# A change to a kernel

A Trainium2 kernel in raw Bass. Each change is traced through the code before it is run; then its result is given, and at the end why.

## The inputs

From the reference program:

~~~python
D_MODEL = 1024
BATCH = 1
SEQ = 512
DEPTH = 2
GRID_W = 64
CTX_LEN = 256
N_MIXERS = 2
D_FF = 4 * D_MODEL
NORM_EPS = 1e-6
ROPE_THETA = 10000.0
DN_HEAD_DIM = 128
DN_HEADS = D_MODEL // DN_HEAD_DIM
DN_WIDTH = DN_HEADS * DN_HEAD_DIM
DN_PROJ = 4 * DN_WIDTH + 4 * DN_HEADS
DN_CONV_W = 5
DN_CHUNK = 64
DA_HEAD_DIM = 64
DA_HEADS = D_MODEL // (2 * DA_HEAD_DIM)
DA_V_DIM = 2 * DA_HEAD_DIM
DA_QK_WIDTH = DA_HEADS * 2 * DA_HEAD_DIM
DA_V_WIDTH = DA_HEADS * DA_V_DIM
DA_PROJ = 2 * DA_QK_WIDTH + DA_V_WIDTH
Q_BLOCK = 128
N_DN_LAYERS = (DEPTH + 1) // 2
N_DA_LAYERS = DEPTH // 2
kernel_name = 'hybrid_deltanet_diffattn_dit_block'
_drawn_inputs = setup_inputs
def setup_inputs(seed: int = 0) -> dict:
    key = jax.random.key(seed)
    ks = jax.random.split(key, 20)
    f32 = jnp.float32
    def normal(k, shape, scale):
        return jax.random.normal(k, shape, f32) * scale
    dt = jnp.exp(jax.random.uniform(ks[12], (N_DN_LAYERS, 2, DN_HEADS), f32,
                                    math.log(1e-3), math.log(1e-1)))
    return {
        'x': normal(ks[0], (BATCH, SEQ, D_MODEL), 1.0),
        'c': normal(ks[1], (BATCH, D_MODEL), 1.0),
        'ctx': normal(ks[2], (BATCH, CTX_LEN, D_MODEL), 1.0),
        'c_ctx': normal(ks[3], (D_MODEL,), 1.0),
        'ada_w': normal(ks[4], (DEPTH, D_MODEL, 6 * D_MODEL), 0.5 * D_MODEL ** -0.5),
        'ada_b': normal(ks[5], (DEPTH, 6 * D_MODEL), 0.02),
        'norm_w': 1.0 + normal(ks[6], (DEPTH, 2, D_MODEL), 0.02),
        'mlp_w1': normal(ks[7], (DEPTH, D_MODEL, D_FF), D_MODEL ** -0.5),
        'mlp_w2': normal(ks[8], (DEPTH, D_FF, D_MODEL), D_FF ** -0.5),
        'dn_w_in': normal(ks[9], (N_DN_LAYERS, D_MODEL, DN_PROJ), D_MODEL ** -0.5),
        'dn_conv': normal(ks[10], (N_DN_LAYERS, DN_CONV_W, 3 * DN_WIDTH), DN_CONV_W ** -0.5),
        'dn_a_log': jnp.log(jax.random.uniform(ks[11], (N_DN_LAYERS, 2, DN_HEADS), f32, 1.0, 16.0)),
        'dn_dt_bias': dt + jnp.log(-jnp.expm1(-dt)),
        'dn_out_norm': 1.0 + normal(ks[13], (N_DN_LAYERS, DN_HEAD_DIM), 0.02),
        'dn_w_out': normal(ks[14], (N_DN_LAYERS, DN_WIDTH, D_MODEL), DN_WIDTH ** -0.5),
        'da_w_qkv': normal(ks[15], (N_DA_LAYERS, D_MODEL, DA_PROJ), D_MODEL ** -0.5),
        'da_lambda': normal(ks[16], (N_DA_LAYERS, 4, DA_HEAD_DIM), 0.1),
        'da_subln': 1.0 + normal(ks[17], (N_DA_LAYERS, DA_V_DIM), 0.02),
        'da_w_out': normal(ks[18], (N_DA_LAYERS, DA_V_WIDTH, D_MODEL), DA_V_WIDTH ** -0.5),
        'final_norm': 1.0 + normal(ks[19], (D_MODEL,), 0.02),
    }
def setup_inputs(seed=0):
    import zlib
    import numpy as np
    out = dict(_drawn_inputs(seed))
    spreads = {}
    factors = {'norm_w': 3.962,
     'dn_out_norm': 8.0,
     'da_lambda': 4.396,
     'da_subln': 8.0,
     'final_norm': 2.842}
    for name, (base, spread) in spreads.items():
        noise = np.random.default_rng([zlib.crc32(name.encode()), seed]).standard_normal(out[name].shape)
        drawn = base * np.exp(spread * noise) if base else spread * noise
        out[name] = jnp.asarray(drawn.astype(out[name].dtype))
    for name, factor in factors.items():
        out[name] = (out[name] * factor).astype(out[name].dtype)
    return out
~~~

## The kernel

This version passes the check below. Parts that the changes do not touch are left out, as marked.

~~~python
from contextlib import ExitStack
import numpy as np
import concourse.bass as bass
from concourse import mybir
F32 = mybir.dt.float32
F32R = mybir.dt.float32r
ACT = mybir.ActivationFunctionType
ALU = mybir.AluOpType
AX_X = mybir.AxisListType.X
P = 128
D = 1024
KC = D // P
CTX, LAT = 256, 512
TOK = CTX + LAT
NT = TOK // P
HEADS = 8
SLOT = TOK + 4
# ... lines 18 to 20 left out
NM = 2 * NT
LATS, CTXS = slice(CTX, TOK), slice(0, CTX)
GROUPS = ((LATS, LAT, 0), (CTXS, CTX, 1))
S_DNIN, S_DNOUT, S_MLP0, S_QKV, S_DAOUT, S_MLP1, S_END = 0, 32, 40, 104, 128, 136, 200
ORDER = (tuple(range(NT)), (1, 0, 5, 4, 3, 2))
def off(c):
    return P * c + (4 if c >= 2 else 0)
def constants():
# ... lines 29 to 32 left out
        for level in range(LEVELS):
# ... lines 34 to 40 left out
    row, col = (n // 64).astype(np.float32), (n % 64).astype(np.float32)
# ... lines 42 to 45 left out
def build(nc, A):
    ctx = ExitStack()
    with ctx:
        top = [16512]
        nc_off = {}
        def at(name, shape, dt=F32, where=None):
            size = int(np.prod(shape[1:])) * 4
            if where is None:
                where = top[0]
                top[0] += (size + 31) // 32 * 32
            nc_off[name] = where
            t = nc.alloc_sbuf_tensor_at(name, shape, dt, offset=where)
            return t
        def sem(name):
            return ctx.enter_context(nc.semaphore(name))
        cst = at("cst", [P, 6, P])
        ident, ones = cst[:, 0, :], cst[:, 1, :]
# ... lines 63 to 68 stand in the diff
        vecT = at("vecT", [P, 3, P])
        mods = at("mods", [P, 2, 48, 2])
        wmod = at("wmod", [P, 4, KC, 2])
# ... lines 72 to 75 left out
        sc32 = at("sc32", [P, 4, 16])
        cT = at("cT", [P, KC, 2])
        eps, one = at("eps", [P, 1]), at("one", [P, 1])
# ... lines 79 to 85 left out
        top[0] = region_s + 12416
        adaw = [at(f"adaw{i}", [P, KC, P]) for i in range(2)]
        region_q = top[0]
        qkv = at("qkv", [P, 24, SLOT])
# ... lines 90 to 93 left out
        xin = at("xin", [P, NT, D], where=region_q)
        sqb = at("sqb", [P, KC, TOK], where=region_q + 24576)
        vecR = at("vecR", [P, 3, P], where=region_q + 49152)
        wgr = at("wgr", [P, KC, 32], where=region_q + 64000)
        wgh = at("wgh", [P, KC, 32], F32R, where=region_q + 65024)
# ... lines 99 to 122 stand in the diff
        mtmp = at("mtmp", [P, 2, TOK], where=region_q + 49152)
        msq = at("msq", [P, 2, TOK], where=region_q + 55296)
        qT = at("qT", [P, HEADS, LAT], where=region_q)
        kT = at("kT", [P, HEADS, TOK], where=region_q + 16384)
        vT = at("vT", [P, HEADS, TOK], where=region_q + 40960)
# ... lines 128 to 143 left out
        pb = [bank[:, i, :] for i in range(8)]
# ... lines 145 to 149 left out
        hi_done, lo_done, proj_done, drained = sem("hi_done"), sem("lo_done"), sem("proj_done"), sem("drained")
# ... lines 151 to 153 left out
        mod_ready = sem("mod_ready")
# ... lines 155 to 158 left out
        sc_all, xT_lat, xT_ctx = sem("sc_all"), sem("xT_lat"), sem("xT_ctx")
        o_sum = [sem(f"o_sum{d}") for d in range(2)]
        ga, gv, gp = sem("ga"), sem("gv"), sem("gp")
        xr_ready, conv_step, silu_done, z_ready, zs = sem("xr_ready"), sem("conv_step"), sem("silu_done"), sem("z_ready"), [sem(f"z_stored{i}") for i in range(2)]
        x_res = sem("x_res")
        relu_done, sq_done, hid_hi, hid_lo = sem("relu_done"), sem("sq_done"), sem("hid_hi"), sem("hid_lo")
        s_lvl, s_zin = sem("s_lvl"), sem("s_zin")
        l2_sq, l2_ss, l2_sd, l2_rc, qk_ready = sem("l2_sq"), sem("l2_ss"), sem("l2_sd"), sem("l2_rc"), sem("qk_ready")
        sc_ready, gu_ready, grow_ps, eg_ready = sem("sc_ready"), sem("gu_ready"), sem("grow_ps"), sem("eg_ready")
# ... lines 168 to 173 stand in the diff
        r_ready = [sem(f"r_ready{d}") for d in range(2)]
        nu_ps = [sem(f"nu_ps{d}") for d in range(2)]
        nu_ready = [sem(f"nu_ready{d}") for d in range(2)]
        o_ps = [sem(f"o_ps{d}") for d in range(2)]
        ds_ps = [sem(f"ds_ps{d}") for d in range(2)]
        s_new = [sem(f"s_new{d}") for d in range(2)]
        head_out = sem("head_out")
# ... lines 181 to 192 left out
        def row(t, i):
            return t[:, ds(i), :].rearrange("p a n -> p (a n)")
        def bc(ap, n):
            return ap.unsqueeze(2).broadcast_to([P, ap.shape[1], n])
        def over(ap, n):
            return ap.unsqueeze(1).broadcast_to([P, n, ap.shape[1]])
        def chunks(t, c0, n):
# ... lines 200 to 210 stand in the diff
        def gate(layer, part, o, v):
            return mods[:, layer, part * KC + o, v:v + 1]
        @block.sync
        def _(sp):
            sp.dma_start(cst[:, :, :], A["cst"].rearrange("p (a n) -> p a n", a=6)).then_inc(s_cst, 16)
            sp.dma_start(vecR[0:48, 0, :], A["ada_b"][0].rearrange("(r n) -> r n", n=P)).then_inc(s_vec, 16)
            sp.dma_start(vecR[48:96, 0, :], A["ada_b"][1].rearrange("(r n) -> r n", n=P)).then_inc(s_vec, 16)
            sp.dma_start(vecR[96:128, 0, :], A["norm_w"].rearrange("i j (r n) -> (i j r) n", n=P)).then_inc(s_vec, 16)
            sp.dma_start(vecR[0:120, 1, :], A["dn_conv"][0].rearrange("w (r n) -> (w r) n", n=P)).then_inc(s_vec, 16)
            sp.dma_start(vecR[120:128, 1, :], A["final_norm"].rearrange("(r n) -> r n", n=P)).then_inc(s_vec, 16)
            sp.dma_start(vecR[0:8, 2, :], A["c"][0].rearrange("(r n) -> r n", n=P)).then_inc(s_vec, 16)
            sp.dma_start(vecR[8:16, 2, :], A["c_ctx"].rearrange("(r n) -> r n", n=P)).then_inc(s_vec, 16)
            sp.dma_start(vecR[16:17, 2, :], A["dn_out_norm"]).then_inc(s_vec, 16)
# ... lines 224 to 253 left out
            with sp.Fori(1, 8) as b:
                dnin_loads(b)
            sp.wait_ge(proj_done, S_DNOUT)
# ... lines 257 to 266 stand in the diff
                for j in range(8):
                    if j < 4:
                        src = w1[:, :, ds(blk * 1024 + 256 * j, 256)]
                    else:
                        src = w2[:, ds(blk * 8, 8), 256 * (j - 4):256 * (j - 3)]
# ... lines 272 to 297 left out
            sp.wait_ge(s_out, 64)
        @block.gpsimd
        def _(pool):
# ... lines 301 to 306 left out
                pool.memset(xr[:, t, 774:776], 0.0).then_inc(pads, 1)
            for h in range(HEADS):
                pool.wait_ge(drained, 24 + h + 1)
# ... lines 310 to 335 stand in the diff
                act.wait_ge(s_raw[slot], nth)
                if not isinstance(s, int) or s >= 2:
                    act.wait_ge(proj_done, s - 1)
                act.activation(whi[par][:, :, :], raw[slot][:, :, par * P:(par + 1) * P], ACT.Copy).then_inc(hi_done, 1)
            def split_next(s, u):
                v = u + 1
                g = (s + 1 - (v % 2)) // 2 if isinstance(s, int) else None
                slot = (v // 2) % 2
                split(s + 1, slot, v % 2, (s - u) * 4 + 16 * (v // 4 + 1))
            def norm(nu_, pre=None):
# ... lines 346 to 365 left out
                for k in range(KC):
                    act.wait_ge(xn_ready, base + k + 1)
                    for cols, n, v in groups:
                        ins = act.activation(xn[:, k % 2, cols], xn[:, k % 2, cols], ACT.Identity,
                                             scale=wmod[:, nu_, k, v:v + 1], bias=gate(layer, part, k, v))
# ... lines 371 to 385 left out
            act.activation(gtmp[:, 2, :, :], gtmp[:, 1, :, :], ACT.Exp, scale=-1.0).then_inc(ga, 1)
            act.activation(sc32[:, 2, :], sc32[:, 0, :], ACT.Exp).then_inc(ga, 1)
            act.activation(gtmp[:, 3, :, :], gates[:, :, 16:32], ACT.Exp, scale=-1.0).then_inc(ga, 1)
            act.wait_ge(ga, 1)
            act.activation(gtmp[:, 2, :, :], gtmp[:, 2, :, :], ACT.Ln, bias=one[:, 0:1]).then_inc(ga, 1)
            act.wait_ge(gv, 10)
            act.activation(allsc[:, 1, :, :], allsc[:, 0, :, :], ACT.Exp).then_inc(ga, 1)
            act.activation(allsc[:, 2, :, :], gtmp[:, 0, :, :], ACT.Exp).then_inc(ga, 1)
            act.activation(allsc[:, 3, :, :].rearrange("p a b -> p (a b)"), pb[7][:, 96:192], ACT.Exp).then_inc(ga, 1)
            def silu_row(s, par):
                act.wait_ge(conv_step, 5 * s + 5)
                act.activation(row(qkv, s), cv[:, par, :], ACT.Silu).then_inc(silu_done, 1)
# ... lines 398 to 404 stand in the diff
                    if z:
                        if s >= 26:
                            act.wait_ge(zs[u % 2], 16 * ((s - 24) // 2))
                        act.activation(zst[:, u % 2, CTXS], pb[2 * (u % 2) + 1][:, 0:CTX], ACT.Silu)
                        act.activation(zst[:, u % 2, LATS], pb[2 * (u % 2)][:, :], ACT.Silu).then_inc(drained, 1)
# ... lines 410 to 414 left out
                    act.activation(xr[:, u % 2, 2:258], pb[2 * (u % 2) + 1][:, 0:CTX], ACT.Copy)
                    act.activation(xr[:, u % 2, 262:774], pb[2 * (u % 2)][:, :], ACT.Copy).then_inc(drained, 1)
            dnin(0, first=True)
            with act.Fori(1, 6) as b:
# ... lines 419 to 467 stand in the diff
                for i in range(2):
                    ins = act.activation(qkv[:, 8 + h, 384 * i:384 * (i + 1)], pb[2 * (h % 4) + i][:, 0:384], ACT.Ln, scale=1.0 / P, bias=eps[:, 0:1])
# ... lines 470 to 475 stand in the diff
            for u in range(8):
                split_next(S_DNOUT + u, u % 4)
            norm(1, pre=S_MLP0)
            def mlp(layer, blk, last=False):
# ... lines 480 to 526 left out
            def attend(h, first=False):
# ... lines 528 to 543 left out
                for t in range(4):
                    for m in range(2):
# ... lines 546 to 549 left out
                        act.activation(pr[:, t % 2, m, :].rearrange("p (a k) -> p a k", a=2), sps[m][:, :, 0:384], ACT.Exp,
                                       scale=0.125, bias=ast[:, 2 + m, t:t + 1],
# ... lines 552 to 579 left out
        def _(dve):
            def split(s, slot, par):
                dve.wait_ge(hi_done, s + 1)
                dve.tensor_tensor(wlo[par][:, :, :], raw[slot][:, :, par * P:(par + 1) * P], whi[par][:, :, :],
                                  ALU.subtract).then_inc(lo_done, 1)
            def split_next(s, u):
                split(s + 1, ((u + 1) // 2) % 2, (u + 1) % 2)
# ... lines 587 to 611 left out
            def take_mods(layer, c0, c1, bank_, first_tile, done):
                dve.wait_ge(ada_done, done)
                n = c1 - c0
                src = pb[bank_][:, 2 * c0:2 * c1].rearrange("p (c v) -> p c v", v=2)
                dve.tensor_tensor(mods[:, layer, c0:c1, :], src, bc(vecT[:, 0, 48 * layer + c0:48 * layer + c1], 2), ALU.add).then_inc(mod_ready, 1)
            def take_wmod(i, n_mod):
                layer, part = i // 2, 3 * (i % 2) + 1
                dve.wait_ge(mod_ready, n_mod)
# ... lines 620 to 625 stand in the diff
            dve.wait_ge(vec_ready, 2)
            for k in range(KC):
                dve.wait_ge(xin_t, k + 1)
# ... lines 629 to 631 left out
            dve.tensor_tensor(wgl[:, :, :], wgr[:, :, :], wgh[:, :, :], ALU.subtract).then_inc(wg_lo, 1)
# ... lines 633 to 648 left out
            link(dve.tensor_tensor(gtmp[:, 0, :, :].rearrange("p a b -> p (a b)"), pb[7][:, 96:192],
                                   allsc[:, 0, :, :].rearrange("p a b -> p (a b)"), ALU.subtract))
            dve.wait_ge(ga, 7)
            dve.tensor_scalar(allsc[:, 1, :, :], allsc[:, 1, :, :], -1.0, None, ALU.mult).then_inc(sc_all, 1)
# ... lines 653 to 659 stand in the diff
                    if not first or u >= 2:
                        dve.wait_ge(silu_done, s - 1)
                    dve.tensor_scalar(cv[:, u % 2, :], xr[:, u % 2, 0:SLOT], vecT[:, 1, ds(s)], None, ALU.mult).then_inc(conv_step, 1)
                    for w in range(1, 5):
                        dve.wait_ge(conv_step, 5 * s + w)
                        dve.scalar_tensor_tensor(cv[:, u % 2, :], xr[:, u % 2, w:w + SLOT], vecT[:, 1, ds(24 * w + s)], cv[:, u % 2, :],
                                                 op0=ALU.mult, op1=ALU.add).then_inc(conv_step, 1)
            dnin(0, first=True)
            with dve.Fori(1, 6) as b:
                dnin(b)
            dnin(6, z=True)
# ... lines 671 to 715 stand in the diff
                        dve.tensor_tensor(Pm[:, 3 * g:3 * g + 3, :], pb[g][:, 0:384].rearrange("p (c i) -> p c i", i=P),
                                          over(lvl[:, g // 2, level, :], 3), ALU.mult).then_inc(p_ready, 1)
# ... lines 718 to 729 stand in the diff
                for t in range(NT):
# ... lines 731 to 745 stand in the diff
                            dve.tensor_tensor(o, pb[4 * d + 2][:, 0:P], o, ALU.add).then_inc(o_sum[d], 1)
                        else:
                            dve.tensor_copy(o, pb[4 * d + 2][:, 0:P]).then_inc(o_sum[d], 1)
                            seen[c] = t
# ... lines 750 to 758 stand in the diff
            dve.wait_ge(s_zin, 16)
            for h in range(HEADS):
                r = qkv[:, 8 + h, 0:TOK]
                dve.wait_ge(f_rc, h + 1)
                dve.scalar_tensor_tensor(r, qkv[:, h, 0:TOK], vecT[:, 2, 16:17], r, op0=ALU.mult, op1=ALU.mult).then_inc(f_y1, 1)
                dve.wait_ge(f_y1, h + 1)
                dve.tensor_tensor(qkv[:, h, 0:TOK], r, zin[:, h, :], ALU.mult).then_inc(f_y, 1)
# ... lines 766 to 771 stand in the diff
                for i, (cols, n, v) in enumerate(groups):
                    x = xT[:, o, cols]
                    ins = dve.scalar_tensor_tensor(x, pb[2 * (u % 2) + i][:, 0:n], gate(layer, part, o, v), x, op0=ALU.mult, op1=ALU.add)
                ins.then_inc(drained, 1)
# ... lines 776 to 884 left out
        def _(pe):
# ... lines 886 to 914 left out
            for k in range(KC):
# ... lines 916 to 918 left out
                for t in range(NT):
                    dst = pb[2 * (k % 2) + 1][:, t * P:(t + 1) * P] if t < 2 else pb[2 * (k % 2)][:, (t - 2) * P:(t - 1) * P]
# ... lines 921 to 935 left out
            def dnin(b, first=False):
                for u in range(4):
                    s = 4 * b + u
                    matmul3(u, hh, hl, GROUPS, s)
                    if first and u == 0:
                        pe.wait_ge(gv, 6)
                        for d in range(2):
                            pe.matmul(pb[7][:, 48 * d:48 * (d + 1)], CUM[d], gdec[:, :, 8 * d:8 * d + 8], start=True, stop=True)
                        pe.matmul(pb[7][:, 96:192], ones, gdec[:, :, :], start=True, stop=True).then_inc(gp, 1)
                    ada(16 + s, u % 2, (s - u) * 8 + 16 * (u // 2 + 9), 6, 16 + s)
# ... lines 946 to 1026 stand in the diff
                    pe.wait_ge(f_sd, h - 3)
                for i in range(2):
                    ins = pe.matmul(pb[2 * (h % 4) + i][:, 0:384], ones, qkv[:, 8 + h, 384 * i:384 * (i + 1)], start=True, stop=True)
# ... lines 1030 to 1122 left out
~~~

## The check

Each version is built for the chip and then run in the instruction-level simulator with its race detector on. The run must end, and the outputs must be finite and agree with the reference within bounds. A version can fail by a data race, a semaphore race, a deadlock, NaN or inf, wrong values, a read of memory that it has not written, or a refusal by the build. The simulator fills memory that was never written with NaN and refuses most reads of bytes that still belong to an earlier tile.

## Change 1, to the kernel above

~~~diff
--- before.py
+++ after.py
@@ -63,6 +63,7 @@
         CUM = (cst[:, 2, :], cst[:, 3, :])
         STRICT = (cst[:, 4, :], cst[:, 5, :])
         xT = at("xT", [P, KC, TOK])
+        region_r = top[0]
         raw = [at(f"raw{i}", [P, KC, 2 * P]) for i in range(2)]
         whi = [at(f"whi{i}", [P, KC, P], F32R) for i in range(2)]
         wlo = [at(f"wlo{i}", [P, KC, P], F32R) for i in range(2)]
@@ -99,24 +100,29 @@
         wgl = at("wgl", [P, KC, 32], F32R, where=region_q + 66048)
         top[0] = region_h
         lvl = at("lvl", [P, 2, LEVELS, P])
-        Am = at("Am", [P, NM, P])
-        TU = at("TU", [P, 2, NM, P])
+        TU = at("TU", [P, 3, NM, P])
         Pm = at("Pm", [P, NM, P])
-        QKT = at("QKT", [P, NM, P])
-        qd = at("qd", [P, NM, P])
-        kN = at("kN", [P, NT, P])
-        vN = at("vN", [P, NT, P])
-        qS = at("qS", [P, SLOT])
-        kS = at("kS", [P, SLOT])
         vS = at("vS", [P, SLOT])
-        SC = at("SC", [P, 5, 2, NT])
-        St = [at(f"S{d}", [P, P]) for d in range(2)]
         rr = [at(f"rr{d}", [P, P]) for d in range(2)]
         nu = [at(f"nu{d}", [P, P]) for d in range(2)]
         nuk = [at(f"nuk{d}", [P, P]) for d in range(2)]
-        assert top[0] <= region_q, (top[0], region_q)
+        Am, QKT, qd, kN, vN, qS, kS, l2b = [], [], [], [], [], [], [], []
+        for i in range(2):
+            if i:
+                assert top[0] <= region_q, (top[0], region_q)
+                top[0] = region_r
+            Am.append(at(f"Am{i}", [P, NM, P]))
+            qd.append(at(f"qd{i}", [P, NM, P]))
+            QKT.append(at(f"QKT{i}", [P, NM, P]))
+            kN.append(at(f"kN{i}", [P, NT, P]))
+            vN.append(at(f"vN{i}", [P, NT, P]))
+            qS.append(at(f"qS{i}", [P, SLOT]))
+            kS.append(at(f"kS{i}", [P, SLOT]))
+            l2b.append(at(f"l2b{i}", [P, 2, SLOT], where=nc_off[f"Am{i}"]))
+        SC = [at(f"SC{i}", [P, 5, 2, NT]) for i in range(2)]
+        St = [at(f"S{d}", [P, P]) for d in range(2)]
+        assert top[0] <= region_r + 32768, top[0]
         OB = vS
-        l2b = at("l2b", [P, 2, SLOT], where=nc_off["QKT"])
         zin = at("zin", [P, HEADS, TOK], where=region_q + 16 * 4 * SLOT)
         hidh = at("hidh", [P, KC, TOK], F32R, where=region_q)
         hidl = at("hidl", [P, KC, TOK], F32R, where=region_q + 24576)
@@ -168,6 +174,7 @@
         x_ready, xm_ready, dec_ready, qd_ready = sem("x_ready"), sem("xm_ready"), sem("dec_ready"), sem("qd_ready")
         vs_ready, kv_t, kv_nat, kk_ps, qk_ps = sem("vs_ready"), sem("kv_t"), sem("kv_nat"), sem("kk_ps"), sem("qk_ps")
         am_step, qkt_step, tu_init = sem("am_step"), sem("qkt_step"), sem("tu_init")
+        qkt_mask = sem("qkt_mask")
         p_ps, p_ready, x_ps, tu_ready, ub_ready = sem("p_ps"), sem("p_ready"), sem("x_ps"), sem("tu_ready"), sem("ub_ready")
         s_init = sem("s_init")
         ks_ps = [sem(f"ks_ps{d}") for d in range(2)]
@@ -200,11 +207,12 @@
             return t[:, off(c0):off(c0) + n * P].rearrange("p (c i) -> p c i", i=P)
         def kview(w):
             return w.rearrange("(k p) n -> p k n", p=P)
-        def tu_ap(g, level):
+        def tu_ap(g, level, par):
             s, d = 1 << level, g // 2
+            u = (1 + par) * NM * P
             par_t, par_u = (0, 1) if d == 0 else (1, 0)
             return bass.AP(TU[:, 0, 0, :].tensor, 3 * g * P + par_t * s,
-                           [[2 * NM * P, P], [NM * P + (par_u - par_t) * s, 2], [2 * s, 3 * P // (2 * s)], [1, s]])
+                           [[3 * NM * P, P], [u + (par_u - par_t) * s, 2], [2 * s, 3 * P // (2 * s)], [1, s]])
         def half(ap, s, par):
             return ap.rearrange("p (b two c) -> p b two c", two=2, c=s)[:, :, par, :]
         norm_tokens = {0: GROUPS, 1: GROUPS, 2: GROUPS, 3: GROUPS[:1], 4: GROUPS[:1]}
@@ -257,10 +265,11 @@
             sp.dma_start(lvl[:, :, :, :], A["lvl"].rearrange("p (d l n) -> p d l n", d=2, l=LEVELS)).then_inc(s_lvl, 16)
             w_out = kview(A["dn_w_out"][0])
             g0 = S_DNOUT // 2
+            sp.wait_ge(head_out, 1 + HEADS)
+            sp.wait_ge(tu_init, HEADS)
             for j in range(4):
                 load_w(g0 + j, j % 2, w_out[:, :, 256 * j:256 * (j + 1)])
                 if j == 1:
-                    sp.wait_ge(head_out, HEADS)
                     sp.dma_start(zin[:, :, :], zdram.rearrange("h p n -> p h n")).then_inc(s_zin, 16)
             def mlp_loads(layer, blk, g0):
                 w1, w2 = kview(A["mlp_w1"][layer]), kview(A["mlp_w2"][layer])
@@ -310,26 +319,39 @@
                 pool.dma_start(zdram[h], zst[:, h % 2, :]).then_inc(zs[h % 2], 16)
             pool.wait_ge(zs[0], 64)
             pool.wait_ge(zs[1], 64)
-            def head_prep(n, first=False):
-                if first:
-                    pool.wait_ge(silu_done, 24)
-                    pool.wait_ge(sc_all, 1)
-                    pool.wait_ge(proj_done, S_DNOUT)
-                else:
-                    pool.wait_ge(head_out, n)
+            def head_rows(n, q):
                 pool.tensor_copy(vS[:, 0:SLOT], row(qkv, 16 + n)).then_inc(vs_ready, 1)
                 for k in range(5):
-                    i = pool.tensor_copy(SC[:, k, :, :],
+                    i = pool.tensor_copy(SC[q][:, k, :, :],
                                          allsc[:, k, :, :].rearrange("p c (d h) -> p d c h", d=2)[:, :, :, ds(n)].rearrange("p d c h -> p d (c h)"))
                 i.then_inc(sc_ready, 1)
                 for d in range(2):
                     g = gdec[:, :, ds(n + 8 * d)].rearrange("p c h -> p (c h)")
-                    pool.tensor_tensor(Pm[:, d * NT:(d + 1) * NT, :], over(CUM[d], NT), bc(g, P), ALU.mult).then_inc(gu_ready, 1)
-                pool.tensor_copy(TU[:, 0, :, :], over(ident, NM))
-                pool.tensor_copy(TU[:, 1, :, :], over(ident, NM)).then_inc(tu_init, 1)
-            head_prep(0, first=True)
-            with pool.Fori(1, HEADS) as n:
-                head_prep(n)
+                    pool.tensor_tensor(QKT[q][:, d * NT:(d + 1) * NT, :], over(CUM[d], NT), bc(g, P), ALU.mult).then_inc(gu_ready, 1)
+                pool.tensor_copy(TU[:, 1 + q, :, :], over(ident, NM))
+            def head_rest(n, q):
+                pool.tensor_tensor(TU[:, 0, :, :], over(ident, NM), over(ident, NM), ALU.mult).then_inc(tu_init, 1)
+                pool.wait_ge(qkt_step, 4 * n + 4)
+                for d in range(2):
+                    m = pool.tensor_tensor(QKT[q][:, NT * d:NT * (d + 1), :], QKT[q][:, NT * d:NT * (d + 1), :], over(CUM[d], NT), ALU.mult)
+                m.then_inc(qkt_mask, 1)
+            pool.wait_ge(silu_done, 24)
+            pool.wait_ge(sc_all, 1)
+            pool.wait_ge(proj_done, S_DNOUT)
+            head_rows(0, 0)
+            head_rest(0, 0)
+            def pair(i, last=False):
+                for q in range(2):
+                    n = 2 * i + q
+                    if last and q:
+                        break
+                    pool.wait_ge(head_out, 1 + n)
+                    head_rows(n + 1, 1 - q)
+                    pool.wait_ge(tu_ready, 28 * n + 28)
+                    head_rest(n + 1, 1 - q)
+            with pool.Fori(0, 3) as i:
+                pair(i)
+            pair(3, last=True)
         @block.scalar
         def _(act):
             def split(s, slot, par, nth):
@@ -398,7 +420,8 @@
             def dnin(b, first=False, z=False):
                 for u in range(4):
                     s = 4 * b + u
-                    split_next(s, u)
+                    if not (z and s == S_DNOUT - 1):
+                        split_next(s, u)
                     if not (first and u == 0) and not (z and s > 24):
                         silu_row(s - 1, (u + 1) % 2)
                     act.wait_ge(proj_done, s + 1)
@@ -419,49 +442,58 @@
                 dnin(b)
             dnin(6, z=True)
             dnin(7, z=True)
-            def head(n, first=False):
-                if first:
-                    act.wait_ge(vs_ready, 1)
-                else:
-                    act.wait_ge(head_out, n)
-                act.activation(l2b[:, 0, :], row(qkv, n), ACT.Square)
-                act.activation(l2b[:, 1, :], row(qkv, 8 + n), ACT.Square).then_inc(l2_sq, 1)
+            def prepare(n, q):
+                act.wait_ge(vs_ready, n + 1)
+                act.activation(l2b[q][:, 0, :], row(qkv, n), ACT.Square)
+                act.activation(l2b[q][:, 1, :], row(qkv, 8 + n), ACT.Square).then_inc(l2_sq, 1)
                 act.wait_ge(l2_ss, n + 1)
                 for i in range(4):
-                    ins = act.activation(l2b[:, i // 2, (i % 2) * 386:(i % 2 + 1) * 386], pb[i][:, 0:386], ACT.Ln, bias=eps[:, 0:1])
+                    ins = act.activation(l2b[q][:, i // 2, (i % 2) * 386:(i % 2 + 1) * 386], pb[4 + i][:, 0:386], ACT.Ln, bias=eps[:, 0:1])
                 ins.then_inc(l2_sd, 1)
                 act.wait_ge(l2_sd, n + 1)
-                act.activation(l2b[:, :, :], l2b[:, :, :], ACT.Exp, scale=-0.5).then_inc(l2_rc, 1)
+                act.activation(l2b[q][:, :, :], l2b[q][:, :, :], ACT.Exp, scale=-0.5).then_inc(l2_rc, 1)
                 act.wait_ge(qk_ready, 2 * n + 2)
                 for g in range(4):
                     act.wait_ge(x_ready, 4 * n + g + 1)
-                    act.activation(qd[:, 3 * g:3 * g + 3, :].rearrange("p c i -> p (c i)"), pb[4 + g][:, 0:384], ACT.Exp).then_inc(eg_ready, 1)
+                    act.activation(qd[q][:, 3 * g:3 * g + 3, :].rearrange("p c i -> p (c i)"), pb[4 + g][:, 0:384], ACT.Exp).then_inc(eg_ready, 1)
                 act.wait_ge(xm_ready, 2 * n + 1)
-                act.activation(QKT[:, :, :], QKT[:, :, :], ACT.Exp).then_inc(dec_ready, 1)
+                act.activation(QKT[q][:, :, :], QKT[q][:, :, :], ACT.Exp).then_inc(dec_ready, 1)
                 act.wait_ge(xm_ready, 2 * n + 2)
-                act.activation(Am[:, :, :], Am[:, :, :], ACT.Exp, scale=-1.0).then_inc(dec_ready, 1)
+                act.activation(Am[q][:, :, :], Am[q][:, :, :], ACT.Exp, scale=-1.0).then_inc(dec_ready, 1)
                 act.wait_ge(kv_t, n + 1)
                 for i in range(4):
-                    dst = (kN, vN)[i // 2][:, 3 * (i % 2):3 * (i % 2) + 3, :]
-                    ins = act.activation(dst.rearrange("p c i -> p (c i)"), pb[i][:, 0:384], ACT.Copy)
+                    dst = (kN, vN)[i // 2][q][:, 3 * (i % 2):3 * (i % 2) + 3, :]
+                    ins = act.activation(dst.rearrange("p c i -> p (c i)"), pb[4 + i][:, 0:384], ACT.Copy)
                 ins.then_inc(kv_nat, 1)
-                for g in range(4):
+            def recur(n, q):
+                def beta_rows(g):
                     act.wait_ge(tu_ready, 28 * n + 24 + g + 1)
                     for m in range(3 * g, 3 * g + 3):
-                        ins = act.activation(TU[:, 1, m, :], TU[:, 1, m, :], ACT.Copy, scale=SC[:, 4, m // NT, m % NT:m % NT + 1])
+                        ins = act.activation(TU[:, 1 + q, m, :], TU[:, 1 + q, m, :], ACT.Copy, scale=SC[q][:, 4, m // NT, m % NT:m % NT + 1])
                     ins.then_inc(ub_ready, 1)
+                beta_rows(0)
+                beta_rows(2)
                 for t in range(NT):
                     for d in range(2):
                         c = ORDER[d][t]
                         act.wait_ge(nu_ps[d], NT * n + t + 1)
+                        act.activation(nuk[d][:, :], pb[4 * d + 1][:, 0:P], ACT.Copy, scale=SC[q][:, 2, d, c:c + 1]).then_inc(nu_ready[d], 1)
                         act.activation(nu[d][:, :], pb[4 * d + 1][:, 0:P], ACT.Copy).then_inc(nu_ready[d], 1)
-                        act.activation(nuk[d][:, :], pb[4 * d + 1][:, 0:P], ACT.Copy, scale=SC[:, 2, d, c:c + 1]).then_inc(nu_ready[d], 1)
-            head(0, first=True)
-            with act.Fori(1, HEADS) as n:
-                head(n)
+                    if t < 2:
+                        beta_rows((3, 1)[t])
+            prepare(0, 0)
+            def pair(i, last=False):
+                prepare(2 * i + 1, 1)
+                recur(2 * i, 0)
+                if not last:
+                    prepare(2 * i + 2, 0)
+                recur(2 * i + 1, 1)
+            with act.Fori(0, 3) as i:
+                pair(i)
+            pair(3, last=True)
             for h in range(HEADS):
                 if h == 0:
-                    act.wait_ge(head_out, HEADS)
+                    act.wait_ge(head_out, 1 + HEADS)
                 act.activation(qkv[:, 8 + h, 0:TOK], qkv[:, h, 0:TOK], ACT.Square).then_inc(f_sq, 1)
             for h in range(HEADS):
                 act.wait_ge(f_ss, h + 1)
@@ -470,6 +502,7 @@
                 ins.then_inc(f_sd, 1)
                 act.wait_ge(f_sd, h + 1)
                 act.activation(qkv[:, 8 + h, 0:TOK], qkv[:, 8 + h, 0:TOK], ACT.Exp, scale=-0.5).then_inc(f_rc, 1)
+            split(S_DNOUT, 0, 0, 4 * S_DNOUT + 16)
             for h in range(HEADS):
                 act.wait_ge(f_y, h + 1)
                 act.activation(hh[:, h, :], qkv[:, h, 0:TOK], ACT.Copy).then_inc(y_hi, 1)
@@ -620,6 +653,7 @@
                 dve.scalar_tensor_tensor(wmod[:, i, :, :], mods[:, layer, part * KC:(part + 1) * KC, :], 1.0,
                                          bc(vecT[:, 0, 96 + 8 * i:104 + 8 * i], 2), op0=ALU.add, op1=ALU.mult).then_inc(a_mods, 1)
                 dve.wait_ge(a_mods, i + 1)
+            dve.memset(sc32[:, 3, 8:16], 0.0).then_inc(head_out, 1)
             dve.wait_ge(vec_t, 1)
             dve.tensor_copy(vecT[:, 0:2, :].rearrange("p a n -> p (a n)"), pb[7][:, 0:256])
             dve.tensor_copy(vecT[:, 2, 0:18], pb[7][:, 256:274]).then_inc(vec_ready, 2)
@@ -653,7 +687,8 @@
             def dnin(b, first=False, z=False):
                 for u in range(4):
                     s = 4 * b + u
-                    split_next(s, u)
+                    if not (z and s == S_DNOUT - 1):
+                        split_next(s, u)
                     if z:
                         continue
                     dve.wait_ge(drained, s + 1)
@@ -671,45 +706,42 @@
             dnin(7, z=True)
             take_mods(0, 16, 48, 6, 16, 48)
             take_wmod(1, 2)
-            def head(n, first=False):
-                dve.wait_ge(vs_ready, n + 1)
+            def unit_length(n, q):
                 dve.wait_ge(l2_rc, n + 1)
-                dve.scalar_tensor_tensor(qS[:, :], l2b[:, 0, :], float(P) ** -0.5, row(qkv, n), op0=ALU.mult, op1=ALU.mult).then_inc(qk_ready, 1)
-                dve.tensor_tensor(kS[:, :], l2b[:, 1, :], row(qkv, 8 + n), ALU.mult).then_inc(qk_ready, 1)
+                dve.scalar_tensor_tensor(qS[q][:, :], l2b[q][:, 0, :], float(P) ** -0.5, row(qkv, n), op0=ALU.mult, op1=ALU.mult).then_inc(qk_ready, 1)
+                dve.tensor_tensor(kS[q][:, :], l2b[q][:, 1, :], row(qkv, 8 + n), ALU.mult).then_inc(qk_ready, 1)
+            def exponents(n, q):
                 dve.wait_ge(sc_ready, n + 1)
+                dve.wait_ge(qk_ready, 2 * n + 2)
                 for g in range(4):
                     dve.wait_ge(grow_ps, 4 * n + g + 1)
-                    dve.tensor_tensor(Am[:, 3 * g:3 * g + 3, :], pb[4 + g][:, 0:384].rearrange("p (c i) -> p c i", i=P),
-                                      bc(SC[:, 0, g // 2, 3 * (g % 2):3 * (g % 2) + 3], P), ALU.subtract).then_inc(x_ready, 1)
+                    dve.tensor_tensor(Am[q][:, 3 * g:3 * g + 3, :], pb[4 + g][:, 0:384].rearrange("p (c i) -> p c i", i=P),
+                                      bc(SC[q][:, 0, g // 2, 3 * (g % 2):3 * (g % 2) + 3], P), ALU.subtract).then_inc(x_ready, 1)
                 dve.wait_ge(x_ready, 4 * n + 4)
-                dve.tensor_scalar(QKT[:, :, :], Am[:, :, :], 0.0, None, ALU.min).then_inc(xm_ready, 1)
+                dve.tensor_scalar(QKT[q][:, :, :], Am[q][:, :, :], 0.0, None, ALU.min).then_inc(xm_ready, 1)
                 dve.wait_ge(xm_ready, 2 * n + 1)
-                dve.tensor_scalar(Am[:, :, :], Am[:, :, :], 0.0, None, ALU.max).then_inc(xm_ready, 1)
-                dve.wait_ge(qk_ready, 2 * n + 2)
+                dve.tensor_scalar(Am[q][:, :, :], Am[q][:, :, :], 0.0, None, ALU.max).then_inc(xm_ready, 1)
+            def decayed_q(n, q):
                 dve.wait_ge(eg_ready, 4 * n + 4)
                 for d in range(2):
-                    dve.tensor_tensor(qd[:, NT * d:NT * d + 2, :], qd[:, NT * d:NT * d + 2, :], chunks(qS, 0, 2), ALU.mult)
-                    ins = dve.tensor_tensor(qd[:, NT * d + 2:NT * d + 6, :], qd[:, NT * d + 2:NT * d + 6, :], chunks(qS, 2, 4), ALU.mult)
+                    dve.tensor_tensor(qd[q][:, NT * d:NT * d + 2, :], qd[q][:, NT * d:NT * d + 2, :], chunks(qS[q], 0, 2), ALU.mult)
+                    ins = dve.tensor_tensor(qd[q][:, NT * d + 2:NT * d + 6, :], qd[q][:, NT * d + 2:NT * d + 6, :], chunks(qS[q], 2, 4), ALU.mult)
                 ins.then_inc(qd_ready, 1)
-                dve.wait_ge(kk_ps, n + 1)
-                dve.wait_ge(dec_ready, 2 * n + 2)
-                for g in range(4):
-                    dve.tensor_tensor(Am[:, 3 * g:3 * g + 3, :].rearrange("p c i -> p (c i)"), pb[4 + g % 2][:, 0:384],
-                                      Am[:, 3 * g:3 * g + 3, :].rearrange("p c i -> p (c i)"), ALU.mult).then_inc(am_step, 1)
+            def with_decay(n, q):
+                for buf, ps, b0, done in ((Am[q], kk_ps, 4, am_step), (QKT[q], qk_ps, 6, qkt_step)):
+                    dve.wait_ge(ps, n + 1)
+                    dve.wait_ge(dec_ready, 2 * n + 2)
+                    for g in range(4):
+                        x = buf[:, 3 * g:3 * g + 3, :].rearrange("p c i -> p (c i)")
+                        dve.tensor_tensor(x, pb[b0 + g % 2][:, 0:384], x, ALU.mult).then_inc(done, 1)
+            def beta_triangle(n, q):
                 dve.wait_ge(am_step, 5 * n + 4)
                 for m in range(NM):
-                    ins = dve.scalar_tensor_tensor(Am[:, m, :], Am[:, m, :], SC[:, 4, m // NT, m % NT:m % NT + 1], STRICT[m // NT],
+                    ins = dve.scalar_tensor_tensor(Am[q][:, m, :], Am[q][:, m, :], SC[q][:, 4, m // NT, m % NT:m % NT + 1], STRICT[m // NT],
                                                    op0=ALU.mult, op1=ALU.mult)
                 ins.then_inc(am_step, 1)
-                dve.wait_ge(qk_ps, n + 1)
-                for g in range(4):
-                    dve.tensor_tensor(QKT[:, 3 * g:3 * g + 3, :].rearrange("p c i -> p (c i)"), pb[6 + g % 2][:, 0:384],
-                                      QKT[:, 3 * g:3 * g + 3, :].rearrange("p c i -> p (c i)"), ALU.mult).then_inc(qkt_step, 1)
-                dve.wait_ge(qkt_step, 6 * n + 4)
-                for d in range(2):
-                    dve.tensor_tensor(QKT[:, NT * d:NT * (d + 1), :], QKT[:, NT * d:NT * (d + 1), :], over(CUM[d], NT), ALU.mult).then_inc(qkt_step, 1)
-                if first:
-                    dve.wait_ge(s_lvl, 16)
+            PIECES = {1: (unit_length,), 2: (exponents,), 3: (decayed_q,), 4: (with_decay,), 5: (beta_triangle,)}
+            def invert(n, q, prepare=True):
                 for level in range(LEVELS):
                     for g in range(4):
                         dve.wait_ge(p_ps, 28 * n + 4 * level + g + 1)
@@ -718,12 +750,16 @@
                     for g in range(4):
                         dve.wait_ge(x_ps, 28 * n + 4 * level + g + 1)
                         if level < LEVELS - 1:
-                            t = tu_ap(g, level)
-                            src = pb[4 + g][:, 0:384].rearrange("p (a b c) -> p a b c", a=2, c=1 << level)
+                            t = tu_ap(g, level, q)
+                            src = pb[g][:, 0:384].rearrange("p (a b c) -> p a b c", a=2, c=1 << level)
                             dve.tensor_tensor(t, t, src, ALU.subtract).then_inc(tu_ready, 1)
                         else:
-                            t = TU[:, 1, 3 * g:3 * g + 3, :][:, :, 64 * (1 - g // 2):64 * (2 - g // 2)]
-                            dve.tensor_tensor(t, t, pb[4 + g][:, 192:384].rearrange("p (m c) -> p m c", m=3), ALU.subtract).then_inc(tu_ready, 1)
+                            t = TU[:, 1 + q, 3 * g:3 * g + 3, :][:, :, 64 * (1 - g // 2):64 * (2 - g // 2)]
+                            dve.tensor_tensor(t, t, pb[g][:, 192:384].rearrange("p (m c) -> p m c", m=3), ALU.subtract).then_inc(tu_ready, 1)
+                    if prepare:
+                        for piece in PIECES.get(level, ()):
+                            piece(n + 1, 1 - q)
+            def recur(n, q):
                 for d in range(2):
                     dve.memset(St[d][:, :], 0.0).then_inc(s_new[d], 1)
                 seen = {}
@@ -731,15 +767,17 @@
                     for d in range(2):
                         c = ORDER[d][t]
                         dve.wait_ge(ks_ps[d], NT * n + t + 1)
-                        dve.scalar_tensor_tensor(rr[d][:, :], pb[4 * d][:, 0:P], SC[:, 1, d, c:c + 1], vN[:, c, :],
+                        dve.scalar_tensor_tensor(rr[d][:, :], pb[4 * d][:, 0:P], SC[q][:, 1, d, c:c + 1], vN[q][:, c, :],
                                                  op0=ALU.mult, op1=ALU.add).then_inc(r_ready[d], 1)
                     for d in range(2):
                         c = ORDER[d][t]
                         dve.wait_ge(ds_ps[d], NT * n + t + 1)
+                        dve.wait_ge(s_new[d], 7 * n + t + 1)
+                        dve.scalar_tensor_tensor(St[d][:, :], St[d][:, :], SC[q][:, 3, d, c:c + 1], pb[4 * d + 3][:, 0:P],
+                                                 op0=ALU.mult, op1=ALU.add).then_inc(s_new[d], 1)
+                    for d in range(2):
+                        c = ORDER[d][t]
                         dve.wait_ge(o_ps[d], NT * n + t + 1)
-                        dve.wait_ge(s_new[d], 7 * n + t + 1)
-                        dve.scalar_tensor_tensor(St[d][:, :], St[d][:, :], SC[:, 3, d, c:c + 1], pb[4 * d + 3][:, 0:P],
-                                                 op0=ALU.mult, op1=ALU.add).then_inc(s_new[d], 1)
                         o = OB[:, c * P:(c + 1) * P]
                         if c in seen:
                             dve.wait_ge(o_sum[1 - d], NT * n + seen[c] + 1)
@@ -750,9 +788,18 @@
                 for d in range(2):
                     dve.wait_ge(o_sum[d], NT * n + NT)
                 dve.tensor_scalar(qkv[:, ds(n), 0:TOK].rearrange("p a n -> p (a n)"), OB[:, 0:TOK], 1.0, None, ALU.mult).then_inc(head_out, 1)
-            head(0, first=True)
-            with dve.Fori(1, HEADS) as n:
-                head(n)
+            for level in range(1, 6):
+                for piece in PIECES[level]:
+                    piece(0, 0)
+            dve.wait_ge(s_lvl, 16)
+            def pair(i, last=False):
+                invert(2 * i, 0)
+                recur(2 * i, 0)
+                invert(2 * i + 1, 1, prepare=not last)
+                recur(2 * i + 1, 1)
+            with dve.Fori(0, 3) as i:
+                pair(i)
+            pair(3, last=True)
             def y_low(h):
                 dve.wait_ge(y_hi, h + 1)
                 dve.tensor_tensor(hl[:, h, :], qkv[:, h, 0:TOK], hh[:, h, :], ALU.subtract).then_inc(y_lo, 1)
@@ -766,6 +813,7 @@
                 if h:
                     y_low(h - 1)
             y_low(HEADS - 1)
+            split(S_DNOUT, 0, 0)
             def residual(s, o, u, layer, part, groups):
                 dve.wait_ge(proj_done, s + 1)
                 dve.wait_ge(drained, s)
@@ -946,81 +994,104 @@
             dnin(0, first=True)
             with pe.Fori(1, 8) as b:
                 dnin(b)
-            def head(n, first=False):
+            def lengths(n, q):
                 pe.wait_ge(l2_sq, n + 1)
-                if first:
-                    pe.wait_ge(drained, S_DNOUT)
-                    pe.wait_ge(mod_ready, 2)
                 for i in range(4):
-                    ins = pe.matmul(pb[i][:, 0:386], ones, l2b[:, i // 2, (i % 2) * 386:(i % 2 + 1) * 386], start=True, stop=True)
+                    ins = pe.matmul(pb[4 + i][:, 0:386], ones, l2b[q][:, i // 2, (i % 2) * 386:(i % 2 + 1) * 386], start=True, stop=True)
                 ins.then_inc(l2_ss, 1)
+            def sums(n, q):
+                pe.wait_ge(l2_sd, n + 1)
                 for g in range(4):
                     pe.wait_ge(gu_ready, 2 * n + g // 2 + 1)
-                    pe.matmul(pb[4 + g][:, 0:384], ones, Pm[:, 3 * g:3 * g + 3, :].rearrange("p c i -> p (c i)"), start=True, stop=True).then_inc(grow_ps, 1)
+                    pe.matmul(pb[4 + g][:, 0:384], ones, QKT[q][:, 3 * g:3 * g + 3, :].rearrange("p c i -> p (c i)"), start=True, stop=True).then_inc(grow_ps, 1)
+            def grams(n, q):
                 pe.wait_ge(qk_ready, 2 * n + 2)
-                for c in range(NT):
-                    pe.transpose(pb[c // 3][:, (c % 3) * P:(c % 3 + 1) * P], kS[:, off(c):off(c) + P], ident)
-                for c in range(NT):
-                    ins = pe.transpose(pb[2 + c // 3][:, (c % 3) * P:(c % 3 + 1) * P], vS[:, off(c):off(c) + P], ident)
-                ins.then_inc(kv_t, 1)
                 pe.wait_ge(eg_ready, 4 * n + 4)
                 for c in range(NT):
-                    k = kS[:, off(c):off(c) + P]
+                    k = kS[q][:, off(c):off(c) + P]
                     ins = pe.matmul(pb[4 + c // 3][:, (c % 3) * P:(c % 3 + 1) * P], k, k, start=True, stop=True)
                 ins.then_inc(kk_ps, 1)
                 for c in range(NT):
-                    ins = pe.matmul(pb[6 + c // 3][:, (c % 3) * P:(c % 3 + 1) * P], kS[:, off(c):off(c) + P], qS[:, off(c):off(c) + P], start=True, stop=True)
+                    ins = pe.matmul(pb[6 + c // 3][:, (c % 3) * P:(c % 3 + 1) * P], kS[q][:, off(c):off(c) + P], qS[q][:, off(c):off(c) + P], start=True, stop=True)
                 ins.then_inc(qk_ps, 1)
+            def token_major(n, q):
+                pe.wait_ge(am_step, 5 * n + 4)
+                pe.wait_ge(qkt_step, 4 * n + 4)
+                for c in range(NT):
+                    pe.transpose(pb[4 + c // 3][:, (c % 3) * P:(c % 3 + 1) * P], kS[q][:, off(c):off(c) + P], ident)
+                for c in range(NT):
+                    ins = pe.transpose(pb[6 + c // 3][:, (c % 3) * P:(c % 3 + 1) * P], vS[:, off(c):off(c) + P], ident)
+                ins.then_inc(kv_t, 1)
+            PIECES = {0: (lengths,), 1: (sums,), 3: (grams,), 5: (token_major,)}
+            def invert(n, q, prepare=True):
                 for level in range(LEVELS):
                     s = 1 << level
                     for g in range(4):
                         if level == 0 and g == 0:
                             pe.wait_ge(am_step, 5 * n + 5)
                             pe.wait_ge(tu_init, n + 1)
-                            pe.wait_ge(kv_nat, n + 1)
                         elif level:
                             pe.wait_ge(tu_ready, 28 * n + 4 * (level - 1) + g + 1)
                         for j in range(3):
                             m = 3 * g + j
-                            ins = pe.matmul(pb[g][:, j * P:(j + 1) * P], Am[:, m, :], TU[:, 1, m, :], start=True, stop=True)
+                            ins = pe.matmul(pb[g][:, j * P:(j + 1) * P], Am[q][:, m, :], TU[:, 1 + q, m, :], start=True, stop=True)
                         ins.then_inc(p_ps, 1)
-                    if level == 0:
-                        pe.wait_ge(qkt_step, 6 * n + 4)
                     for g in range(4):
                         pt, pu = ((0, 1), (1, 0))[g // 2]
                         pe.wait_ge(p_ready, 28 * n + 4 * level + g + 1)
                         for j in range(3):
                             m = 3 * g + j
                             if level < LEVELS - 1:
-                                pe.matmul(pb[4 + g][:, 64 * j:64 * (j + 1)].rearrange("p (b c) -> p b c", c=s), Pm[:, m, :],
+                                pe.matmul(pb[g][:, 64 * j:64 * (j + 1)].rearrange("p (b c) -> p b c", c=s), Pm[:, m, :],
                                           half(TU[:, 0, m, :], s, pt), start=True, stop=True)
-                            ins = pe.matmul(pb[4 + g][:, 192 + 64 * j:192 + 64 * (j + 1)].rearrange("p (b c) -> p b c", c=s), TU[:, 0, m, :],
+                            ins = pe.matmul(pb[g][:, 192 + 64 * j:192 + 64 * (j + 1)].rearrange("p (b c) -> p b c", c=s), TU[:, 0, m, :],
                                             half(Pm[:, m, :], s, pu), start=True, stop=True)
                         ins.then_inc(x_ps, 1)
-                pe.wait_ge(ub_ready, 4 * n + 4)
-                pe.wait_ge(qkt_step, 6 * n + 6)
-                pe.wait_ge(qd_ready, n + 1)
+                    if prepare:
+                        for piece in PIECES.get(level, ()):
+                            piece(n + 1, 1 - q)
+            def recur(n, q, ready=True):
                 for t in range(NT):
+                    if t == 0:
+                        pe.wait_ge(ub_ready, 4 * n + 2)
+                        pe.wait_ge(qkt_mask, n + 1)
+                        pe.wait_ge(qd_ready, n + 1)
+                        pe.wait_ge(kv_nat, n + (2 if ready else 1))
+                        pe.wait_ge(tu_ready, 28 * n + 28)
+                    elif t in (2, 3):
+                        pe.wait_ge(ub_ready, 4 * n + t + 1)
                     for d in range(2):
                         c = ORDER[d][t]
                         pe.wait_ge(s_new[d], 7 * n + t + 1)
-                        pe.matmul(pb[4 * d][:, 0:P], kS[:, off(c):off(c) + P], St[d][:, :], start=True, stop=True).then_inc(ks_ps[d], 1)
+                        pe.matmul(pb[4 * d][:, 0:P], kS[q][:, off(c):off(c) + P], St[d][:, :], start=True, stop=True).then_inc(ks_ps[d], 1)
                         if t:
                             pe.wait_ge(o_sum[d], NT * n + t)
-                        pe.matmul(pb[4 * d + 2][:, 0:P], St[d][:, :], qd[:, NT * d + c, :], start=True, stop=False)
+                        pe.matmul(pb[4 * d + 2][:, 0:P], St[d][:, :], qd[q][:, NT * d + c, :], start=True, stop=False)
                     for d in range(2):
                         c = ORDER[d][t]
                         pe.wait_ge(r_ready[d], NT * n + t + 1)
-                        pe.matmul(pb[4 * d + 1][:, 0:P], TU[:, 1, NT * d + c, :], rr[d][:, :], start=True, stop=True).then_inc(nu_ps[d], 1)
+                        pe.matmul(pb[4 * d + 1][:, 0:P], TU[:, 1 + q, NT * d + c, :], rr[d][:, :], start=True, stop=True).then_inc(nu_ps[d], 1)
                     for d in range(2):
                         c = ORDER[d][t]
                         pe.wait_ge(nu_ready[d], 2 * (NT * n + t) + 1)
-                        pe.matmul(pb[4 * d + 2][:, 0:P], nu[d][:, :], QKT[:, NT * d + c, :], start=False, stop=True).then_inc(o_ps[d], 1)
+                        pe.matmul(pb[4 * d + 3][:, 0:P], kN[q][:, c, :], nuk[d][:, :], start=True, stop=True).then_inc(ds_ps[d], 1)
+                    for d in range(2):
+                        c = ORDER[d][t]
                         pe.wait_ge(nu_ready[d], 2 * (NT * n + t) + 2)
-                        pe.matmul(pb[4 * d + 3][:, 0:P], kN[:, c, :], nuk[d][:, :], start=True, stop=True).then_inc(ds_ps[d], 1)
-            head(0, first=True)
-            with pe.Fori(1, HEADS) as n:
-                head(n)
+                        pe.matmul(pb[4 * d + 2][:, 0:P], nu[d][:, :], QKT[q][:, NT * d + c, :], start=False, stop=True).then_inc(o_ps[d], 1)
+            pe.wait_ge(drained, S_DNOUT)
+            pe.wait_ge(mod_ready, 2)
+            for level in (0, 1, 3, 5):
+                for piece in PIECES[level]:
+                    piece(0, 0)
+            def pair(i, last=False):
+                invert(2 * i, 0)
+                recur(2 * i, 0)
+                invert(2 * i + 1, 1, prepare=not last)
+                recur(2 * i + 1, 1, ready=not last)
+            with pe.Fori(0, 3) as i:
+                pair(i)
+            pair(3, last=True)
             for h in range(HEADS):
                 pe.wait_ge(f_sq, h + 1)
                 if h >= 4:
~~~

### Trace

1. The diff, in order:
   - Allocation: `region_r` is marked before `raw`. TU grows to 3 planes. Am, QKT, qd, kN, vN, qS, kS and l2b become pairs, set 1 lying over raw/whi/wlo. SC and St follow there.
   - `qkt_mask` is new, and `tu_ap` takes `par`.
   - sync: the w_out loads move behind `head_out` and `tu_init`.
   - gpsimd: `head_rows`/`head_rest` run one head ahead, and Pool now masks QKT.
   - scalar: `prepare` (banks 4-7) and `recur`; the split of step 32 moves later.
   - vector: a memset raises `head_out` once; PIECES run between inversion levels; `recur` reads o after both St updates.
   - tensor: P and X products both use banks 0-3, preparation uses banks 4-7, recurrence uses all eight.

2. Space in region_r. Set 1: Am, qd, QKT 3·6144 = 18432; kN, vN 6144; qS, kS 2·3104 = 6208. That is 30784. SC adds 2·256 and St adds 1024: 32320. `assert top[0] <= region_r + 32768` holds by 448 bytes. For set 0 the region grows by about 4.9 KB over the old layout (TU +6144, l2b free, SC and St gone). The first assert depends on `region_h`, whose line is left out, so that total cannot be formed.

3. Does anything still use raw/whi/wlo when SC[0] and set 1 are first written? Pool waits `proj_done, S_DNOUT`, so all 32 projection steps have been consumed. The split of step 32 is skipped by `if not (z and s == S_DNOUT - 1)`. It returns as `split(S_DNOUT, 0, 0, 4 * S_DNOUT + 16)`, threshold 144. The old call gave (31-3)·4 + 16·2 = 144, and group 16 is slot 0's ninth load, also 144. The sync loads follow `head_out, 1 + HEADS` = 9, reached by the one memset plus eight heads. zin goes out at j = 1, ahead of the load that would need split 33, so no cycle forms there.

4. `tu_ap`: row pitch 3·12·128 matches the new TU. With par 0 the U plane starts at NM·P, with par 1 at 2·NM·P, which is `TU[:, 1 + q]`. Both halves stay inside a group's 384 columns.

5. Aliasing of l2b on Am: `unit_length` reads l2b, then `exponents` waits `qk_ready, 2n+2` before writing Am. PE's reads of l2b precede `l2_ss`. QKT first holds the g·CUM operand; `exponents` writes it only after all four `grow_ps`. These orders stand.

6. Preparation banks 4-7 for head n+1 inside invert(n): lengths → `l2_sd` → sums → `eg_ready` → grams → `am_step`/`qkt_step` → transposes → `kv_nat`. Each reuse waits on the last reader. Before recur(n) takes banks 4-7, `pe.wait_ge(kv_nat, n + 2)` holds it, and for head 7 `ready=not last` lowers this to 8.

7. Beta scaling: Scalar scales groups 0, 2, then 3 after t=0 and 1 after t=1. PE at t=0 needs chunks 0 and 1: groups 0 and 2, `ub_ready` 4n+2. At t=2 direction 1 uses chunk 5, group 3, wait 4n+3. At t=3 direction 0 uses chunk 3, group 1, wait 4n+4. The counts fit. The swap of nuk and nu matches the swapped products: `ds` waits the first increment, `o` the second.

8. vS is also OB. Pool writes vS for head n+1 after `head_out, 1 + n`, meaning head n-1 is finished. PE transposes it at level 5 of invert(n), before any o product of head n. Vector's first OB write in recur(n) waits `o_ps`, later on the same PE stream. The slot is safe.

9. Banks inside an inversion. P(g) goes to `pb[g]`; Vector masks it and raises `p_ready`; X(g) overwrites `pb[g]` after that wait; the next level's P(g) waits `tu_ready`. Within levels this is ordered.

10. Now the turn from recur(n) to invert(n+1), n = 0. PE's last instructions at t=5 are `pb[3]` and `pb[7]` (ds), then `pb[2]` and `pb[6]` (o). The only waits there are `nu_ready`, which cover Scalar's reads of banks 1 and 5; `r_ready` covers banks 0 and 4. Vector still has to read `pb[3]` in the St update and `pb[2]` in `dve.tensor_tensor(o, pb[4 * d + 2][:, 0:P], o, ALU.add)`. Their completion shows in `s_new[0]` = 7 and `o_sum[0]` = 6. Does PE wait for either before invert(1) writes banks 2 and 3?

11. In invert(1), level 0, g=0, PE waits `am_step, 5 * n + 5` = 10 and `tu_init, n + 1` = 2. am_step reaches 10 in `beta_triangle(1, 1)`, which Vector runs at level 5 of invert(0), before recur(0). tu_init reaches 2 in `head_rest(1, 1)`, which Pool runs once `tu_ready` is 28, the end of inversion 0; it does not wait for recur(0) either. So both waits say nothing about t=5. For g = 1, 2, 3 at level 0 neither branch applies (`elif level:` is false), so there is no wait. PE goes on to `pb[2][:, 0:384]` and `pb[3][:, 0:384]` with start=True.

12. Could another path close it? `s_new[d], 7n+t+1` at t=5 asks for 6, the value before the last update. `o_sum[d], NT*n+t` asks for 5, covering t=4 only. The first PE wait on Vector after the turn is `p_ready` at 29, and it comes after all four P products are issued. The old stream had `l2_sq`, which Scalar gave only after `head_out`, and `kv_nat`; now `lengths` runs after level 0 and kv_nat sits in `recur`. Vector's program order constrains only Vector. Hence PE's write to bank 2 and Vector's read of the final o of direction 0 are unordered, and so are the write to bank 3 and the read of ds. The Trainium skill's PSUM page says that a TensorE write and a VectorE read on one bank and quadrant must be guarded by a semaphore, since the hardware neither arbitrates nor stalls.

13. Banks 6 and 7 at the same turn: `lengths(2, 0)` comes after PE's level-0 `p_ready` waits, which Vector raises only after its recur(0) reads. They close; the hole is banks 2 and 3 alone.

14. Deadlock check: Pool head_rest(n+1) needs tu_ready of head n and qkt_step 4(n+1)+4, from invert(n) on Vector; PE recur(n) needs only qkt_mask n+1. Scalar's prepare(n+1) needs `vs_ready` n+2, which follows `head_out` n+1. No cycle appears, so the run reaches the turn.

15. Weighing: the unordered pair of steps 10-12 exists at every head boundary on every schedule and is first met when head 1's inversion starts. If Vector is late, the last o and ds values would also be wrong, but the detector should meet the missing order first. The unseen `region_h` sum and other uses of `sc32[:, 3, 8:16]` are lesser risks. The forecast is a data race on PSUM banks 2 and 3 between PE's level-0 products and Vector's last recurrence reads.

Verdict before the run: it fails with a data race (chance of passing: 7 in 100).

### Result

The version failed with a data race.

~~~text
RaceCondition: Single-core race (core 0)
WRITE(vS_88) without proper synchronization with prior op READ(vS_88) which is PE instruction #2161, but this WRITE is only synchronized with PE instructions through #2154.
Prior Instruction I-6770 :  PE Matmult out=[dt.float32@bank_set+3072:[[4096, 128], [1, 128]]] in=[dt.float32@cst_49_set:[[768, 128], [1, 128]], dt.float32@vS_88_set:[[772, 128], [1, 128]]] start_tensor_calc=True stop_tensor_calc=True is_transpose=True tile_size=(128, 128) tile_position=(0, 0) 
Current Instruction I-744 :  PL TensorCopy out=[dt.float32@vS_88_set:[[772, 128], [1, 772]]] in=[dt.float32@qkv_75_set:R[Pool_tmp_751][[18528, 128], [1, 772]]]  update:S[vs_ready]++1
~~~

## Trying a fix

Pool's TensorCopy into vS lacks order after PE #2161, a transpose reading vS into element 3072 of the banks, bank 6; it is ordered only after PE #2154, likely the last gram product. Step 8 misses the first turn: the new memset already makes `head_out` 1, so `pool.wait_ge(head_out, 1 + n)` passes at n = 0. `head_rest(0, 0)` waits `qkt_step` 4, but `token_major(0, 0)` transposes vS after that count. The repair needs PE's `kv_t` 1 before `head_rows(1, 1)`; later turns follow a recurrence already past the transposes. The same slip, a reuse without its last reader, stands in steps 10 to 12: PE needs `s_new[0]` = 7n + 7 and `o_sum[0]` = 6n + 6 before the next inversion writes banks 2 and 3.

~~~diff
--- before.py
+++ after.py
@@ -341,4 +341,5 @@
             head_rows(0, 0)
             head_rest(0, 0)
+            pool.wait_ge(kv_t, 1)
             def pair(i, last=False):
                 for q in range(2):
@@ -1080,4 +1081,6 @@
                         pe.wait_ge(nu_ready[d], 2 * (NT * n + t) + 2)
                         pe.matmul(pb[4 * d + 2][:, 0:P], nu[d][:, :], QKT[q][:, NT * d + c, :], start=False, stop=True).then_inc(o_ps[d], 1)
+                pe.wait_ge(s_new[0], 7 * n + 7)
+                pe.wait_ge(o_sum[0], NT * n + NT)
             pe.wait_ge(drained, S_DNOUT)
             pe.wait_ge(mod_ready, 2)
~~~

`kv_t` reaches 1 after the last vS transpose of head 0, and its next increment needs `vs_ready` 2 from Pool, so the wait is ordered and cannot deadlock. At the turn, Vector's last counts depend only on PE products already issued; the next `s_new` and `o_sum` increments follow later `p_ps`. Banks 4 to 7 stay guarded by `p_ready`. The remaining risk is an overlay whose lines are left out, such as set 0 over `adaw`. Chance of passing: 83 in 100.

The patched version passed the check.

The vS race no longer shows, and the patched version passes; it was not run on a chip. The patch cures the reported fault. No run tested the two waits on `s_new[0]` and `o_sum[0]` alone, so the need for them rests on the code. They give up the overlap of the next inversion's first products with Vector's last reads of banks 2 and 3; the change otherwise stays.

## Why change 1 failed

The rule that decides is in the Trainium skill's overview: engines run in parallel and order only through semaphores, so the hazard is real on a chip. Before the change `pool.wait_ge(head_out, n)`, with no extra increment, meant that head n-1 was complete before its vS was replaced. Pool now masks QKT before it copies head 1's vS, but that orders nothing against PE's transposes.

The trace in hindsight. Right outcome by a wrong cause. Step 8 decides and is false: "The slot is safe." It checked vS against OB but not head n's vS against head n+1's copy at n = 0. Step 15 is false in its forecast of "a data race on PSUM banks 2 and 3": the reported race is on vS and is met earlier, at head 1's vS copy. What step 15 says of the bank pair itself, that it is first met when head 1's inversion starts, is right.

The run stopped at the vS copy, so step 14 is false where it says "the run reaches the turn". The counts of steps 10 to 12 are right (`am_step` 10, `tu_init` 2, `p_ready` 29, `s_new` 6, `o_sum` 5). Step 12 is false in calling `p_ready` at 29 the first PE wait on Vector after the turn: the `am_step` wait of step 11 comes first, but it covers nothing of recur(0), so the conclusion holds. That second fault stands in the failing code, and the patched version lacks it because PE waits for the last counts of `s_new[0]` and `o_sum[0]`. No result confirms it, since no run had the vS wait without these two. The `region_h` sum in step 2 rested on left-out lines; the build raised no refusal.

To carry over. When a counter gains a starting increment so that a pipelined loop can run one head ahead, evaluate its first wait by hand and check that it covers the previous readers of each single-copy buffer, here vS. Then check the same at each turn for PSUM banks that the next stage overwrites.
